# A change to a kernel

A Trainium2 kernel in raw Bass. Each change is traced through the code before it is run; then its result is given, and at the end why.

## The inputs

From the reference program:

~~~python
D_MODEL = 2048
BATCH = 1
SEQ = 128
DEPTH = 1
DEC_BATCH = 1
DEC_SEQ = 512
PAST_LEN = 128
GRID_W = 64
DN_HEADS = 8
DN_DK = 128
DN_DV = 128
DN_CONV = 5
ML_HEADS = 4
ML_DK = 128
ML_DV = 256
CHUNK = 64
N_EXPERTS = 16
EC_CAPACITY = 2
D_EXPERT = 1024
N_MOD = 6
EPS = 1e-6
DN_QK = DN_HEADS * DN_DK
DN_V = DN_HEADS * DN_DV
ML_QK = ML_HEADS * ML_DK
ML_V = ML_HEADS * ML_DV
DN_CONV_CH = 2 * DN_QK + DN_V
IN_SIZES = (DN_QK, DN_QK, DN_V, DN_V, 2 * DN_HEADS, 2 * DN_HEADS,
            ML_QK, ML_QK, ML_V, ML_V, 2 * ML_HEADS, 2 * ML_HEADS,
            D_MODEL, D_MODEL)
D_IN = sum(IN_SIZES)
kernel_name = 'hybrid_deltanet_mlstm_ec_diffusion_step'
_drawn_inputs = setup_inputs
def setup_inputs(seed: int = 0) -> dict:
    key = jax.random.key(seed)
    ks = iter(jax.random.split(key, 40))
    f32 = jnp.float32
    D = D_MODEL
    def nrm(shape, scale):
        return jax.random.normal(next(ks), shape, f32) * scale
    def gain(shape):
        return 1.0 + nrm(shape, 0.02)
    dt = jnp.exp(jax.random.uniform(next(ks), (DEPTH, 2, DN_HEADS), f32, -6.9, -2.3))
    a_init = jax.random.uniform(next(ks), (DEPTH, 2, DN_HEADS), f32, 1.0, 16.0)
    f_bias = jax.random.uniform(next(ks), (DEPTH, 2, ML_HEADS), f32, 3.0, 6.0)
    return {
        'x_prompt': nrm((BATCH, SEQ, D), 1.0),
        'x_sample': nrm((DEC_BATCH, DEC_SEQ, D), 1.0),
        'state_dn': nrm((DEC_BATCH, DEPTH, 2, DN_HEADS, DN_DK, DN_DV), 0.1),
        'state_ml_c': nrm((DEC_BATCH, DEPTH, 2, ML_HEADS, ML_DK, ML_DV), 0.1),
        'state_ml_n': nrm((DEC_BATCH, DEPTH, 2, ML_HEADS, ML_DK), 0.1),
        'state_ml_m': nrm((DEC_BATCH, DEPTH, 2, ML_HEADS), 0.5),
        'c': nrm((DEC_BATCH, D), 1.0),
        'c_ctx': nrm((D,), 1.0),
        'w_mod': nrm((DEPTH, D, N_MOD * D), 0.5 * D ** -0.5),
        'b_mod': nrm((DEPTH, N_MOD * D), 0.02),
        'pre1_gain': gain((DEPTH, D)),
        'w_in': nrm((DEPTH, D, D_IN), D ** -0.5),
        'b_in': nrm((DEPTH, D_IN), 0.02),
        'dn_conv_w': nrm((DEPTH, DN_CONV, DN_CONV_CH), DN_CONV ** -0.5),
        'dn_a_log': jnp.log(a_init),
        'dn_dt_bias': dt + jnp.log(-jnp.expm1(-dt)),
        'dn_onorm': gain((DEPTH, DN_DV)),
        'ml_i_bias': nrm((DEPTH, 2, ML_HEADS), 0.1),
        'ml_f_bias': f_bias,
        'ml_onorm': gain((DEPTH, ML_HEADS, ML_DV)),
        'w_up_a': nrm((DEPTH, DN_V, D), DN_V ** -0.5),
        'w_up_b': nrm((DEPTH, ML_V, D), ML_V ** -0.5),
        'w_out': nrm((DEPTH, D, D), D ** -0.5),
        'post1_gain': gain((DEPTH, D)),
        'pre2_gain': gain((DEPTH, D)),
        'w_router': nrm((DEPTH, D, N_EXPERTS), D ** -0.5),
        'w_gate': nrm((DEPTH, N_EXPERTS, D, D_EXPERT), D ** -0.5),
        'w_up': nrm((DEPTH, N_EXPERTS, D, D_EXPERT), D ** -0.5),
        'w_down': nrm((DEPTH, N_EXPERTS, D_EXPERT, D), D_EXPERT ** -0.5),
        'post2_gain': gain((DEPTH, D)),
    }
def setup_inputs(seed=0):
    import zlib
    import numpy as np
    out = dict(_drawn_inputs(seed))
    spreads = {}
    factors = {'state_ml_c': 2.963,
     'state_ml_n': 4.22,
     'state_ml_m': 2.889,
     'ml_onorm': 4.866,
     'post1_gain': 3.479,
     'post2_gain': 8.0}
    for name, (base, spread) in spreads.items():
        noise = np.random.default_rng([zlib.crc32(name.encode()), seed]).standard_normal(out[name].shape)
        drawn = base * np.exp(spread * noise) if base else spread * noise
        out[name] = jnp.asarray(drawn.astype(out[name].dtype))
    for name, factor in factors.items():
        out[name] = (out[name] * factor).astype(out[name].dtype)
    return out
~~~

## The kernel

This version passes the check below. Parts that the changes do not touch are left out, as marked.

~~~python
from contextlib import ExitStack
import numpy as np
import concourse.bass as bass
from concourse import mybir
ALU = mybir.AluOpType
ACT = mybir.ActivationFunctionType
F32 = mybir.dt.float32
F32R = mybir.dt.float32r
BF16 = mybir.dt.bfloat16
U32 = mybir.dt.uint32
AX = mybir.AxisListType
P = 128
# ... lines 13 to 17 left out
GRID_W = 64
# ... lines 19 to 27 left out
LEVELS = [1, 2, 4, 8, 16, 32, 64]
# ... lines 29 to 40 left out
V_PRE2 = V_POST1 + KT
V_POST2 = V_PRE2 + KT
V_BIN = V_POST2 + KT
V_CONV = V_BIN + N_TILES + 1
V_L2S = V_CONV + 24 * 5
# ... lines 46 to 52 stand in the diff
def wait(eng, sem, value):
    if not (isinstance(value, int) and value == 0):
        eng.wait_ge(sem, value)
class Bank:
    def __init__(self, tensor, filled, emptied, names):
        self.t, self.filled, self.emptied = tensor, filled, emptied
        self.before = {name: n for n, name in enumerate(names)}
    def wait_free(self, eng, step, fill):
        wait(eng, self.emptied, self.before[step, fill])
    def wait_filled(self, eng, step, fill):
        wait(eng, self.filled, self.before[step, fill] + 1)
    def wait_emptied(self, eng, step, fill):
        wait(eng, self.emptied, self.before[step, fill] + 1)
# ... lines 66 to 69 left out
        self.sem = sem
# ... lines 71 to 79 left out
def h4(ap):
    return ap.rearrange("p (h n) -> p h n", h=4)
def per_head(ap, n):
    return ap.unsqueeze(2).to_broadcast([P, ap.shape[1], n])
def all_heads(ap, heads=4):
    return ap.unsqueeze(1).to_broadcast([P, heads, ap.shape[1]])
# ... lines 86 to 95 left out
MOD_GROUPS = 6
# ... lines 97 to 127 left out
def phase_front(nc, k):
# ... lines 129 to 132 left out
    with ExitStack() as mem:
# ... lines 134 to 179 left out
        CUT = CHUNKS[0][1] - NP_TOK
# ... lines 181 to 203 left out
        bank = [[k.bank[2 * b], k.bank[2 * b + 1]] for b in range(2)]
# ... lines 205 to 218 left out
        with nc.Block() as block:
            @block.sync
            def _(sp):
                sp.dma_start(k.chan[:], k.d_chan).then_inc(s["chan_in"], 16)
# ... lines 223 to 444 left out
            def _(act):
# ... lines 446 to 475 left out
                def high(o):
                    place = FRONT_PLACE["win", o]
                    wait_landed(act, place)
                    act.activation(w_hi[1 - o % 2][:].rearrange("p k n -> p (k n)"), ring[place % FRONT_SLOTS][:],
                                   ACT.Copy).then_inc(s["win_high"], 1)
# ... lines 481 to 526 left out
                def to_columns(out, banks, b, r0=0, r1=P):
                    out = out[r0:r1, NP_TOK:T].rearrange("p (c r) -> p r c", r=ROWS)
                    cut = CUT // GRID_W
# ... lines 530 to 543 left out
                def s_high(i, out, src):
                    act.wait_ge(s["s_sum"], i + 1)
                    act.activation(out, src, ACT.Copy).then_inc(s["s_high"], 1)
                def part_high(p, j):
# ... lines 548 to 554 left out
                    act.activation(part_hi[m % HI_SLOTS][:], part(p, j)[:], ACT.Copy).then_inc(s["part_high"], 1)
# ... lines 556 to 599 left out
            def _(dve):
# ... lines 601 to 609 left out
                def store_mod(g):
                    dve.wait_ge(s["mod_turned"], g + 1)
                    src = mod_turn(g)[:].rearrange("p (u j c) -> p u j c", u=4, j=4)
                    for part_ in (0, 1) if g < 2 else (g,):
                        j0, jn, m0 = (2 * part_, 2, part_ * KT + 8 * g) if g < 2 else (0, 4, part_ * KT)
                        add = dve.tensor_tensor(
# ... lines 616 to 619 left out
                    add.then_inc(s["mod_stored"], 1)
# ... lines 621 to 651 left out
                def square(n):
                    dve.wait_ge(s["silu"], n + 2)
                    dve.wait_ge(s["ones"], n + 1)
                    dve.tensor_tensor(sq[:], sl[n % 2][:], sl[n % 2][:], ALU.mult).then_inc(s["sq"], 1)
                def normalize(n):
# ... lines 657 to 661 left out
                    dve.tensor_tensor(ob[b][:], sl[b][:], rt[:], ALU.mult).then_inc(s["normed"], 1)
# ... lines 663 to 724 left out
                combine(s1, s1, full(a_lo[1][1]), ALU.add).then_inc(s["s_sum"], 1)
# ... lines 726 to 750 left out
                for p in range(N_PAIRS):
                    na, nb = PAIR_TILE + 2 * p, PAIR_TILE + 2 * p + 1
                    turned = na < T_MLQ + PERM_TILES
                    cut = CUT // GRID_W
# ... lines 755 to 759 left out
                    if p == 0:
                        combine(s4_sum, s4_sum, full(s2_lo[:]), ALU.subtract)
                        combine(s4_sum, s4_sum, full(a_lo[0][1]), ALU.add).then_inc(s["s_sum"], 1)
# ... lines 763 to 805 left out
                    dve.tensor_tensor(c21, shaped(bank_c[:, 0:HALF_T]), c21, ALU.add).then_inc(s["out_made"], 1)
# ... lines 807 to 810 left out
                    if turned:
                        add_out(ob[1][:, 0:P], bank_d[:, 0:P], bias(nb), u2[:, 0:P])
                        made = add_out(columns_of(ob[1][:], 0, cut), grid(bank_d[:, P:HALF_T]), bias(nb),
# ... lines 814 to 818 left out
                        t_sum(p + 1, T4)
                    split_low(part_number(p, B22) + HI_SLOTS)
def with_gain(dve, k, out, gain, part, plus):
    for c in range(2):
        dve.scalar_tensor_tensor(out=out[:, :, c], in0=k.modT[:, part * KT:(part + 1) * KT, c], scalar=plus,
# ... lines 824 to 829 stand in the diff
def dn_left_out(q):
    return {FIRST_STEP: ("QS", "KS", *(FRESH if q % 2 else ())), 3: FRESH, LAST_STEP: (*FRESH, "S")}
B_FILLS = [["vT", "QK"] + [f"XY{s}" for s in LEVELS[1:]] + ["QS", "S"], ["vT", "QK", "QS", "S"]]
EARLY_HEADS = (3, 4)
def a_names(q):
    names = in_steps(A_FILLS[q % 2], dn_left_out(q))
    for step in EARLY_HEADS:
        names.remove((step, "G"))
        names.insert(names.index((step - 1, "XTend")) + 1, (step, "G"))
    return names
def columns(ap, s, other, heads=P):
    if s == P // 2:
        return bass.AP(ap.tensor, ap.offset + (s if other else 0), [list(ap.ap[0]), [heads, 4], [1, s]])
    pair = [s, 2] if other else [3 * s, 2]
    return bass.AP(ap.tensor, ap.offset + (s if other else 0),
                   [list(ap.ap[0]), [heads, 4], [4 * s, P // (4 * s)], pair, [1, s]])
def phase_deltanet(nc, k):
    with ExitStack() as mem:
# ... lines 848 to 853 left out
        XT, KK, vn, vs = (quads(n) for n in ("XT", "keys_keys", "vnew", "vweighted"))
        NT = [sb(f"LT{p}", [P, 2, 4, P]) for p in range(2)]
        E, O = ([[sb(f"X_{n}{p}_{b}", [P, 4, P]) for b in range(2)] for p in range(2)] for n in ("even", "odd"))
        Y = [sb(f"Y{p}", [P, 4, P]) for p in range(2)]
        strip = [[sb(f"LT_level{s}_{p}", [P, 4, P]) for s in LEVELS] for p in range(2)]
        S = [[sb(f"S{'ps'[x]}{q}", [P, 4, P]) for q in range(4)] for x in range(2)]
        A = [Bank(k.bank[q], k.sem(f"dnA_filled{q}"), k.sem(f"dnA_emptied{q}"), a_names(q)) for q in range(4)]
        B = [Bank(k.bank[4 + q], k.sem(f"dnB_filled{q}"), k.sem(f"dnB_emptied{q}"), in_steps(B_FILLS[q % 2], dn_left_out(q))) for q in range(4)]
# ... lines 862 to 864 left out
        zeroed, state_in, prompt_done, state_out = (k.sem(n) for n in ("dn_zeroed", "dn_state_in", "dn_prompt_done",
                                                                       "dn_state_out"))
        QUADS = [(q, q % 2, 4 * (q // 2)) for q in range(4)]
        x24, e24, l24, gg = (mem.enter_context(nc.sbuf_tensor(n, [P, TT, 24], F32)) for n in (
            "gate_x", "gate_e", "gate_l", "gate_gg"))
# ... lines 870 to 875 stand in the diff
        spilled, v_back, kk_back, qk_back = (k.sem("dn_" + n) for n in ("spilled", "v_back", "kk_back", "qk_back"))
        SPILLED = {1: 16 * 12, 2: 16 * 20}
        def keys_of(step, q):
            return (q - q % 2, q, q, q ^ 1, q)[step]
        def tile_at(step, d):
            return step if d == 0 or step == 0 else TT - step
        def values_of(step, q):
            return q - q % 2 if step == FIRST_STEP else q
        def cut(eng, p, n):
            s = LEVELS[n]
            both = NT[p][:]
            lower_upper = bass.AP(both.tensor, both.offset, [list(both.ap[0]), [P, 4], [2 * s, P // (2 * s)],
                                                             [4 * P + s, 2], [1, s]])
            cells = dict(b=P // (2 * s), two=2)
            mask = k.level(n).rearrange("p (b two s) -> p b two s", **cells).unsqueeze(1)
            return eng.tensor_tensor(strip[p][n][:].rearrange("p h (b two s) -> p h b two s", **cells), lower_upper,
                                     mask.to_broadcast([P, 4, P // (2 * s), 2, s]), ALU.mult)
# ... lines 893 to 895 left out
        with nc.Block() as block:
            @block.sync
            def _(sp):
# ... lines 899 to 907 left out
                B[2].wait_filled(sp, 0, "vT")
# ... lines 909 to 922 left out
                for d in range(2):
                    B[2 + d].wait_filled(sp, 1, "vT")
                    fetch(2, (2, TT - 2), d, 16, 24, v_landed)
                for q in range(4):
                    B[q].wait_emptied(sp, 1, "vT")
                    keep(KEEP_V1, q, vtok)
                for q in range(4):
                    A[q].wait_emptied(sp, 1, "KK")
                    keep(KEEP_KK1, q, KK)
                for q in range(4):
                    B[q].wait_emptied(sp, 1, "QK")
                    keep(KEEP_QK1, q, vn)
                next_keys(2)
                for q in range(4):
                    B[q].wait_emptied(sp, 2, "vT")
                    keep(KEEP_V2, q, vtok)
                for q in range(4):
                    B[q].wait_emptied(sp, 2, "QK")
# ... lines 941 to 946 left out
                for q in range(4):
                    A[q].wait_filled(sp, 2, "O")
                    bring(KEEP_QK2, q, vn, qk_back)
                for p in range(2):
                    sp.wait_ge(LT_made[p], 4)
# ... lines 952 to 957 left out
                for q in range(4):
                    A[q].wait_filled(sp, 3, "O")
# ... lines 960 to 968 left out
            def _(pool):
                pool.memset(k.o_dn[:], 0.0)
                for q in range(4):
                    pool.memset(S[0][q][:], 0.0)
                pool.drain().then_inc(zeroed, 1)
                def strips_of(step, tiles, _):
# ... lines 975 to 981 stand in the diff
            def _(pe):
                def fill(bank, step, name, args, width=P):
                    bank.wait_free(pe, step, name)
                    for h in range(4):
# ... lines 986 to 990 left out
                def turn(bank, step, name, src):
                    bank.wait_free(pe, step, name)
                    for h in range(4):
                        mm = pe.transpose(bank.t[:, h * P:(h + 1) * P], src(h), k.ident)
                    mm.then_inc(bank.filled, 1)
                def wait_rows(step, d, arrived):
                    pe.wait_ge(arrived[0 if step == FIRST_STEP else d], 16 if step == FIRST_STEP else 16 * (step + 1 - d))
                def queries_state(step, q, d, h0, x):
                    fill(B[q], step, "QS", lambda h: [(staged[d][:, h0 + h, :], S[x][q][:, h, :])])
# ... lines 1000 to 1004 left out
                def body(step, tiles, x):
# ... lines 1006 to 1008 left out
                    for q, d, h0 in fresh:
# ... lines 1010 to 1012 left out
                        turn(B[q], step, "vT", lambda h: read[d][:, 16 + h0 + h, :])
                    if step == FIRST_STEP:
                        pe.wait_ge(bf, 3)
                    if step not in EARLY_HEADS:
                        decay_rows(step)
                    for q, d, h0 in fresh:
                        fill(A[q], step, "KK", lambda h: [(kh(h), kh(h))])
                    for q, d, h0 in fresh:
                        fill(B[q], step, "QK", lambda h: [(kh(h), read[d][:, h0 + h, :])])
                    for p in range(2):
                        pe.wait_ge(first_strip[p], step + 1)
                        turn(A[2 * p], step, "XY1", lambda h: strip[p][0][:, h, :])
                    if not fresh:
                        for q, d, h0 in QUADS[1::2]:
                            wait_rows(step, d, landed)
                            queries_state(step, q, d, h0, x)
                    for n, s in enumerate(LEVELS[1:], 1):
                        c = (n + 1) % 2
                        for p in range(2):
# ... lines 1032 to 1044 stand in the diff
                        pe.wait_ge(even_ready[p], step * 7 + 7) if d == 0 else B[2 * p].wait_emptied(pe, step, "XY64")
                        pe.wait_ge(carried[p], step * 6 + 6)
                        turn(A[q], step, "XTend", lambda h: (E, O)[d][p][0][:, h, :])
                    if step + 1 in EARLY_HEADS:
                        decay_rows(step + 1)
                    pe.wait_ge(zeroed, 1) if x == 0 else pe.wait_ge(state_in, 64)
                    if step > FIRST_STEP:
# ... lines 1052 to 1055 left out
                    for q, d, h0 in QUADS:
                        if step > FIRST_STEP:
                            A[q].wait_filled(pe, step, "KS")
                        else:
                            B[2 * (q // 2)].wait_filled(pe, step, "QK")
                            B[2 * (q // 2)].wait_emptied(pe, step, "vT")
# ... lines 1062 to 1064 left out
                    for q, d, h0 in QUADS:
                        fill(A[q], step, "O", lambda h: [(sc[q][:, h, :], vn[q][:, h, :])])
                        if step < LAST_STEP:
                            keys = ktok[keys_of(step, q)]
# ... lines 1069 to 1076 left out
            def _(act):
# ... lines 1078 to 1089 left out
                def decays(step):
                    for q, d, h0 in QUADS:
# ... lines 1092 to 1096 left out
                        ex.then_inc(A[q].emptied, 1)
                def body(step, tiles, x):
                    fresh = {0: QUADS[0::2], 1: QUADS, 2: QUADS}.get(step, ())
                    for q, d, h0 in fresh:
                        A[q].wait_filled(act, step, "kT")
                        act.activation(ktok[q][:], h4(A[q].t[:]), ACT.Copy).then_inc(A[q].emptied, 1)
                        B[q].wait_filled(act, step, "vT")
                        act.activation(vtok[q][:], h4(B[q].t[:]), ACT.Copy).then_inc(B[q].emptied, 1)
                    if step not in EARLY_HEADS:
# ... lines 1106 to 1112 stand in the diff
                    for n, s in enumerate(LEVELS[1:], 1):
# ... lines 1114 to 1122 stand in the diff
                                           ).then_inc(carried[p], 1)
                    for q, d, h0 in QUADS:
                        A[q].wait_filled(act, step, "XTend")
                        act.activation(XT[q][:], h4(A[q].t[:]), ACT.Copy).then_inc(A[q].emptied, 1)
                    if step + 1 in EARLY_HEADS:
# ... lines 1128 to 1130 left out
                    for q, d, h0 in QUADS:
                        A[q].wait_filled(act, step, "P")
                        for h in range(4):
                            c = d * 8 + h0 + h
                            ex = act.activation(vn[q][:, h, :], A[q].t[:, h * P:(h + 1) * P], ACT.Copy,
                                                scale=col(k.beta[:], tiles[d], c, c + 1))
                            if step < LAST_STEP:
# ... lines 1138 to 1143 stand in the diff
                dve.tensor_tensor(x24[:, :, 0:16], k.gates[:, :, 16:32], all_heads(k.rowp[:, R_DT:R_DT + 16], TT),
                                  ALU.add)
                dve.scalar_tensor_tensor(out=x24[:, :, 16:24], in0=k.gates[:, :, 40:48], scalar=-1.0,
                                         in1=all_heads(k.rowp[:, R_FB:R_FB + 8], TT), op0=ALU.mult, op1=ALU.subtract)
                dve.drain()
                dve.scalar_tensor_tensor(out=e24[:], in0=x24[:], scalar=-1.0, in1=x24[:], op0=ALU.mult, op1=ALU.min
                                         ).then_inc(bf, 1)
                dve.tensor_copy(k.ident_bf[:], k.ident)
                for d in range(2):
                    dve.tensor_copy(k.neg_bf[:, d, :], k.neg[d])
                dve.tensor_tensor(k.ci[:], k.gates[:, :, 32:40], all_heads(k.rowp[:, R_IB:R_IB + 8], TT), ALU.add)
                dve.wait_ge(ba, 1)
                dve.scalar_tensor_tensor(out=gg[:], in0=x24[:], scalar=0.0, in1=l24[:], op0=ALU.max, op1=ALU.add)
                dve.drain()
                dve.scalar_tensor_tensor(out=gg[:, :, 0:16], in0=gg[:, :, 0:16], scalar=-1.0,
                                         in1=all_heads(al[:], TT), op0=ALU.mult, op1=ALU.mult)
                dve.tensor_scalar(gg[:, :, 16:24], gg[:, :, 16:24], -1.0, None, ALU.mult)
# ... lines 1161 to 1169 left out
                dve.tensor_scalar(k.nG[:], k.G[:], -1.0, None, ALU.mult)
# ... lines 1171 to 1174 left out
                dve.tensor_scalar(k.neg_eG[:], k.eG[:], -1.0, None, ALU.mult)
                dve.tensor_tensor(k.bw[:], k.beta[:], k.wS[:], ALU.mult)
                dve.drain()
                dve.wait_ge(zeroed, 1)
                def carry(p, n):
                    s, b = LEVELS[n], n % 2
                    old, heads = (k.ident, 0) if n == 0 else (O[p][1 - b][:], P)
                    dve.tensor_copy(columns(E[p][b][:], s, True), columns(old, s, True, heads))
                    dve.tensor_copy(columns(O[p][b][:], s, False), columns(old, s, False, heads))
                def triangles(step, p):
                    for q, d, h0 in QUADS[2 * p:2 * p + 2]:
# ... lines 1186 to 1195 stand in the diff
                        for h in range(4):
                            c = d * 8 + h0 + h
                            op = dve.scalar_tensor_tensor(
                                out=NT[p][:, 1 - d, h, :], in0=keys[:, h, :],
                                scalar=col(k.beta[:], tile_at(step, d), c, c + 1), in1=DT[q][:, h, :],
                                op0=ALU.mult, op1=ALU.mult)
# ... lines 1202 to 1208 stand in the diff
                    bank.wait_filled(dve, step, f"XY{s}")
                    old, heads = (k.ident, 0) if n == 0 else (E[p][1 - b][:], P)
                    product = bank.t[:]
                    if n > 0:
                        dve.wait_ge(carried[p], step * 6 + n)
                    dve.tensor_tensor(columns(E[p][b][:], s, False), columns(old, s, False, heads),
                                      columns(product, s, False), ALU.subtract).then_inc(even_ready[p], 1)
                    dve.tensor_tensor(columns(O[p][b][:], s, True), columns(old, s, True, heads),
                                      columns(product, s, True), ALU.subtract).then_inc(bank.emptied, 1)
                def body(step, tiles, x):
# ... lines 1219 to 1236 stand in the diff
                                op = dve.tensor_tensor(sc[q][:], h4(B[q - d].t[:]), DT[q][:], ALU.mult)
                                if d == 1:
                                    op.then_inc(B[q - 1].emptied, 1)
                        if step > FIRST_STEP and n == 2:
                            for q, d, h0 in QUADS:
                                if step < 3:
                                    B[q].wait_emptied(dve, step, "QK")
                                else:
                                    dve.wait_ge(qk_back, 64 * (step - 2))
                                dve.tensor_tensor(sc[q][:], vn[q][:], DT[q][:], ALU.mult)
                    if step > FIRST_STEP:
                        for q, d, h0 in QUADS:
                            B[q].wait_filled(dve, step, "QS")
                            for h in range(4):
                                c = d * 8 + h0 + h
                                o = col(k.o_dn[:], tiles[d], (h0 + h) * P, (h0 + h + 1) * P)
                                op = dve.scalar_tensor_tensor(out=o, in0=B[q].t[:, h * P:(h + 1) * P],
                                                              scalar=col(k.eG[:], tiles[d], c, c + 1), in1=o,
                                                              op0=ALU.mult, op1=ALU.add)
                            op.then_inc(B[q].emptied, 1)
# ... lines 1257 to 1261 left out
                            for h in range(4):
                                c = d * 8 + h0 + h
                                op = dve.scalar_tensor_tensor(out=vtok[q][:, h, :], in0=A[q].t[:, h * P:(h + 1) * P],
                                                              scalar=col(k.neg_eG[:], tiles[d], c, c + 1),
                                                              in1=vtok[q][:, h, :], op0=ALU.mult, op1=ALU.add)
                            op.then_inc(A[q].emptied, 1)
                    dve.drain()
# ... lines 1269 to 1274 stand in the diff
                            dve.drain()
                        o = col(k.o_dn[:], tiles[d], h0 * P, (h0 + 4) * P)
                        dve.tensor_tensor(o, o, A[q].t[:], ALU.add).then_inc(A[q].emptied, 1)
                        if step < LAST_STEP:
                            B[q].wait_filled(dve, step, "S")
                            for h in range(4):
                                c = d * 8 + h0 + h
                                op = dve.scalar_tensor_tensor(out=S[x][q][:, h, :], in0=S[x][q][:, h, :],
                                                              scalar=col(k.eT[:], tiles[d], c, c + 1),
                                                              in1=B[q].t[:, h * P:(h + 1) * P], op0=ALU.mult,
                                                              op1=ALU.add)
                            op.then_inc(B[q].emptied, 1)
# ... lines 1287 to 1290 left out
M_FILLS = {"A": ["kT", "QK", "NP1", "NP3"], "B": ["v01", "NQ0", "NQ2", "S0", "S2"],
           "C": ["v23", "NQ1", "NQ3", "S1", "S3"], "D": ["Cbc", "Mbc", "NP0", "NP2"]}
ML_LEFT_OUT = {FIRST_STEP: [f"NQ{h}" for h in range(4)], LAST_STEP: ["kT"] + [f"S{h}" for h in range(4)]}
def phase_mlstm(nc, k):
    DA = DV_ML + 1
    with ExitStack() as mem:
# ... lines 1297 to 1304 left out
        S = [dirs(f"C{'ps'[x]}", [P, 4, DA]) for x in range(2)]
# ... lines 1306 to 1309 left out
        bank = [{f: Bank(k.bank[4 * d + n], k.sem(f"ml{f}_filled{d}"), k.sem(f"ml{f}_emptied{d}"), in_steps(M_FILLS[f], ML_LEFT_OUT))
                 for n, f in enumerate("ABCD")} for d in range(2)]
# ... lines 1312 to 1327 left out
        with nc.Block() as block:
# ... lines 1329 to 1366 left out
            def _(pe):
                def body(step, tiles, x, buf, loads):
# ... lines 1369 to 1417 left out
                    else:
                        pe.wait_ge(zeroed, 1)
                        for d in range(2):
                            bank[d]["B"].wait_emptied(pe, step, "v01")
# ... lines 1422 to 1437 left out
            def _(act):
# ... lines 1439 to 1446 left out
                def body(step, tiles, x, buf, loads):
                    for d in range(2):
                        b = bank[d]
                        if step < LAST_STEP:
                            b["A"].wait_filled(act, step, "kT")
                            wait(act, s[d]["kw"], step)
                            act.activation(ktok[d][:], h4(b["A"].t[:]), ACT.Copy).then_inc(b["A"].emptied, 1)
                        for n, f in enumerate("BC"):
                            b[f].wait_filled(act, step, ("v01", "v23")[n])
                            act.activation(vtok[d][:, 2 * n:2 * n + 2, 0:DV_ML],
                                           b[f].t[:].rearrange("p (h n) -> p h n", h=2), ACT.Copy
                                           ).then_inc(b[f].emptied, 1)
                    for d in range(2):
# ... lines 1460 to 1465 left out
                        act.drain().then_inc(b["D"].emptied, 1)
# ... lines 1467 to 1472 left out
                    for h in range(4):
                        for d in range(2):
                            if step > FIRST_STEP:
                                fq = "BC"[h % 2]
                                bank[d][fq].wait_filled(act, step, f"NQ{h}")
                                act.activation(nu[step % 2][d][:, h, :], bank[d][fq].t[:, 0:DA], ACT.Copy,
                                               scale=inter[d][:, h:h + 1]).then_inc(bank[d][fq].emptied, 1)
# ... lines 1480 to 1493 left out
            def _(dve):
# ... lines 1495 to 1523 left out
                def body(step, tiles, x):
                    for d in range(2):
                        b = bank[d]
                        b["D"].wait_filled(dve, step, "Cbc")
                        dve.tensor_reduce(mx[d][:], h4(b["D"].t[:]), AX.X, ALU.max).then_inc(b["D"].emptied, 1)
# ... lines 1529 to 1535 left out
                        dve.tensor_scalar(enm[step % 2][d][:], bM[d][:], -1.0, None, ALU.mult).then_inc(s[d]["enm"], 1)
# ... lines 1537 to 1539 left out
                    for d in range(2):
# ... lines 1541 to 1543 left out
                        dve.scalar_tensor_tensor(out=PT[d][:], in0=h4(b["A"].t[:]), scalar=K_SCALE, in1=ET[d][:],
                                                 op0=ALU.mult, op1=ALU.mult).then_inc(b["A"].emptied, 1)
# ... lines 1546 to 1550 left out
                    for h in range(4):
                        for d in range(2):
# ... lines 1553 to 1555 left out
                            if step == FIRST_STEP:
                                dve.tensor_copy(this[:, h, :], b[fp].t[:, 0:DA]).then_inc(b[fp].emptied, 1)
                            else:
                                b[fq].wait_emptied(dve, step, f"NQ{h}")
                                dve.tensor_tensor(this[:, h, :], this[:, h, :], b[fp].t[:, 0:DA], ALU.add
                                                  ).then_inc(b[fp].emptied, 1)
# ... lines 1562 to 1572 left out
                    for h in range(4 if step < LAST_STEP else 0):
                        for d in range(2):
                            f = bank[d]["BC"[h % 2]]
                            f.wait_filled(dve, step, f"S{h}")
                            dve.scalar_tensor_tensor(out=S[x][d][:, h, :], in0=S[x][d][:, h, :],
                                                     scalar=carry[d][:, h:h + 1], in1=f.t[:, 0:DA],
                                                     op0=ALU.mult, op1=ALU.add).then_inc(f.emptied, 1)
# ... lines 1580 to 1591 left out
def phase_branch_outputs(nc, k):
    with ExitStack() as mem:
# ... lines 1594 to 1605 left out
        with nc.Block() as block:
# ... lines 1607 to 1619 left out
            def _(act):
# ... lines 1621 to 1626 left out
                for n in range(2):
                    act.wait_ge(k.merge_landed[n], 16)
                    act.activation(k.merge_hi[n][:], k.merge_ring[:, n], ACT.Copy).then_inc(first_high, 1)
# ... lines 1630 to 1636 left out
            def _(dve):
                def scale_dn(t):
                    v = k.o_dn[:, t, :].rearrange("p (h n) -> p h n", n=P)
                    dve.tensor_tensor(v, v, per_head(k.dn_rs[:, t, :], P), ALU.mult).then_inc(dn_scaled, 1)
# ... lines 1641 to 1689 left out
def phase_merge(nc, k):
    def overlay(stack, specs):
        return [stack.enter_context(nc.sbuf_tensor(n, shape, dt)) for n, shape, dt in specs]
    with ExitStack() as mem:
# ... lines 1694 to 1744 left out
        with nc.Block() as block:
# ... lines 1746 to 1884 left out
            def _(act):
                def high(n):
# ... lines 1887 to 1889 left out
                    act.activation(w_hi[n % 2][:], slot(n), ACT.Copy).then_inc(s["w_high"], 1)
# ... lines 1891 to 1927 left out
                def high_expert(n):
                    act.wait_ge(k.expert_landed[n], 16)
                    act.activation(first_hi[n][:], h4(k.expert_ring[:, n]), ACT.Copy).then_inc(k.we_high, 1)
# ... lines 1931 to 1985 left out
            def _(dve):
# ... lines 1987 to 1994 left out
                def merge(n):
# ... lines 1996 to 2004 left out
                    dve.tensor_tensor(y[:, n, :], gated[0][:], gated[1][:], ALU.add).then_inc(s["merged"], 1)
                    dve.drain()
                def means(group):
                    a, b = GROUPS[group][0], GROUPS[group][-1] + 1
                    dve.wait_ge(s["evicted"], 12 if group == 0 else N_FILLS)
                    dve.tensor_reduce(mean[:, a:b], ssq[:, a:b, :], AX.X, ALU.add).then_inc(s["meaned"], 1)
# ... lines 2011 to 2021 left out
                def add_x(t):
                    dve.wait_ge(x_in[t % 2], 16 * (t // 2 + 1))
                    dve.tensor_tensor(xb[t % 2][:], xb[t % 2][:], y2[:, t, :], ALU.add).then_inc(s["x1_done"], 1)
# ... lines 2025 to 2142 left out
def phase_experts(nc, k):
# ... lines 2144 to 2147 left out
    with ExitStack() as mem:
# ... lines 2149 to 2180 left out
        with nc.Block() as block:
# ... lines 2182 to 2201 left out
            def _(pool):
# ... lines 2203 to 2208 left out
                for e in range(N_EXP):
# ... lines 2210 to 2215 left out
                    pool.indirect_dma_start(k.d_y[:, :], bass.IndirectOffsetOnAxis(ap=k.idx[:, e:e + 1], axis=0),
                                            ye[e % 2][:], None, compute_op=ALU.add).then_inc(s["scattered"], 16)
# ... lines 2218 to 2341 left out
            def _(dve):
# ... lines 2343 to 2354 left out
                def hidden(e, c):
# ... lines 2356 to 2358 left out
                    dve.tensor_tensor(hr[:], up_bank[c][0:CAP, :], sg[:], ALU.mult).then_inc(s["hidden"], 1)
# ... lines 2360 to 2388 left out
                def finish(t, parts):
# ... lines 2390 to 2392 left out
                    for cs in parts:
                        dve.scalar_tensor_tensor(out=x1[:, t, cs], in0=gained(t)[:, cs], scalar=rstd[:, t:t + 1],
                                                 in1=x1[:, t, cs], op0=ALU.mult, op1=ALU.add).then_inc(added, 1)
# ... lines 2396 to 2402 left out
def build(nc, ins, outs):
    with ExitStack() as ctx:
# ... lines 2405 to 2417 left out
        k.bank = [ctx.enter_context(nc.psum_tensor(f"bank{b}", [P, 512], F32)) for b in range(8)]
        k.const = sb(ctx, "const", [P, N_CONST])
        k.chan = sb(ctx, "chan", [P, N_CHAN])
# ... lines 2421 to 2423 left out
        k.a1 = sb(ctx, "a1", [P, KT, 2])
        k.vec = sb(ctx, "late_vectors", [P, 4, 2, KT])
        k.g1, k.a2, k.s2, k.g2 = (k.vec[:, v].rearrange("p c k -> p k c") for v in range(4))
        k.ident = k.const[:, C_ID:C_ID + P]
# ... lines 2428 to 2433 stand in the diff
        with ExitStack() as front:
            k.gates = sb(front, "gates", [P, TT, 48])
            with ExitStack() as split:
                _, k.h_lo_sum = (split.enter_context(nc.sbuf_tensor(n, [P, 2, KT, T // 2], F32, side="right"))
# ... lines 2438 to 2489 left out
def mod_tiles(w):
    halves = w.reshape(KT, P, MOD_GROUPS, 2, 1024)[:, :, 0:2].transpose(3, 0, 1, 2, 4)
# ... lines 2492 to 2499 left out
def lay_out(x):
    f = np.float32
    w_in, b_in = x["w_in"][0], x["b_in"][0]
    cuts = np.cumsum([0, 1024, 1024, 1024, 1024, 16, 16, 512, 512, 1024, 1024, 8, 8, 2048, 2048])
# ... lines 2504 to 2507 left out
    w_gates = np.concatenate([w_in[:, part[n]] for n in gates] + [np.zeros((D, P - 48), f)], 1)
    w_tiles = np.concatenate([tiles_of(w_in[:, part[n]]) for n in order] + [tiles_of(w_gates)])
    chan = np.zeros((P, N_CHAN), f)
    cond = np.stack([x["c_ctx"], x["c"][0]], 1)
    chan[:, V_COND:V_BMOD] = cond.reshape(KT, P, 2).transpose(1, 0, 2).reshape(P, 2 * KT)
    chan[:, V_BMOD:V_PRE1] = channels(x["b_mod"][0])
    for at, n in ((V_PRE1, "pre1_gain"), (V_POST1, "post1_gain"), (V_PRE2, "pre2_gain"), (V_POST2, "post2_gain")):
        chan[:, at:at + KT] = channels(x[n][0])
    chan[:, V_BIN:V_CONV - 1] = np.concatenate([channels(b_in[part[n]]) for n in order], 1)
    chan[0:48, V_CONV - 1] = np.concatenate([b_in[part[n]] for n in gates])
    chan[:, V_CONV:V_L2S] = x["dn_conv_w"][0].reshape(5, 24, P).transpose(2, 1, 0).reshape(P, 120)
# ... lines 2519 to 2524 stand in the diff
    return {
        "d_const": constants(), "d_chan": chan, "d_rowp": np.ascontiguousarray(np.broadcast_to(row, (P, N_ROWP))),
        "d_x": np.concatenate([x["x_prompt"][0], x["x_sample"][0]]),
        "d_wmod": mod_tiles(x["w_mod"][0]), "d_win": w_tiles,
        "d_sdn": x["state_dn"][0, 0], "d_smc": x["state_ml_c"][0, 0], "d_smn": x["state_ml_n"][0, 0],
        "d_wup": np.concatenate([tiles_of(x["w_up_a"][0]), tiles_of(x["w_up_b"][0])], 2),
        "d_wout": halves_of(x["w_out"]),
        "d_wrouter": np.ascontiguousarray(x["w_router"][0].reshape(KT, P, N_EXP).transpose(1, 0, 2)),
# ... lines 2533 to 2537 left out
def kernel(**inputs):
    import concourse.bacc as bacc
    from concourse.bass_utils import run_bass_kernel_spmd
    arrays = lay_out({n: np.asarray(a) for n, a in inputs.items()})
# ... lines 2542 to 2548 left out
~~~

## The check

Each version is built for the chip and then run in the instruction-level simulator with its race detector on. The run must end, and the outputs must be finite and agree with the reference within bounds. A version can fail by a data race, a semaphore race, a deadlock, NaN or inf, wrong values, a read of memory that it has not written, or a refusal by the build. The simulator fills memory that was never written with NaN and refuses most reads of bytes that still belong to an earlier tile.

## Change 1, to the kernel above

~~~diff
--- before.py
+++ after.py
@@ -46,7 +46,8 @@
 V_L2B = V_L2S + 16
 V_DNG = V_L2B + 16
 V_MLG = V_DNG + 1
-N_CHAN = V_MLG + 8
+V_ROW = V_MLG + 8
+N_CHAN = V_ROW + 1
 R_DT, R_FB, R_IB, R_AL, R_M0 = 0, 16, 24, 32, 48
 N_ROWP = 56
 MASKED_ROW = -1.0
@@ -824,6 +825,7 @@
                                  in1=k.chan[:, gain:gain + KT], op0=ALU.add, op1=ALU.mult)
 A_FILLS = [["kT", "G", "KK", *first] + [f"{x}{s}" for s in LEVELS[1:]] + ["XTend", "KS", "P", "O"]
            for x, first in (("Y", ["XY1"]), ("XT", []))]
+A_FILLS[1].remove("XT2")
 FIRST_STEP, LAST_STEP = 0, TT - 1
 FRESH = ("kT", "vT", "KK", "QK")
 KEEP_V1, KEEP_KK1, KEEP_QK1, KEEP_V2, KEEP_QK2 = range(5)
@@ -870,6 +872,8 @@
         al = sb("gate_al", [P, 16])
         bf, ba, bp = (k.sem(n) for n in ("gates_by_vector", "gates_by_scalar", "gates_by_tensor"))
         gate_bank = k.bank[7]
+        XT_made = [k.sem(f"dn_XT_made{p}") for p in range(2)]
+        base_ready = [k.sem(f"dn_base_ready{p}") for p in range(2)]
         first_strip, strips, even_ready, carried, LT_made = (
             [k.sem(f"dn_{n}{p}") for p in range(2)] for n in ("first_strip", "strips", "even_ready", "carried",
                                                               "LT_made"))
@@ -975,7 +979,7 @@
                     for n in range(1, len(LEVELS)):
                         for p in range(2):
                             if n == 1:
-                                pool.wait_ge(LT_made[p], step + 1)
+                                pool.wait_ge(first_strip[p], step + 1)
                             cut(pool, p, n).then_inc(strips[p], 1)
                 steps(pool, strips_of)
             @block.tensor
@@ -1032,13 +1036,19 @@
                             pe.wait_ge(even_ready[p], step * 7 + n)
                             if n > 1:
                                 pe.wait_ge(carried[p], step * 6 + (n - 1))
+                            elif step in EARLY_HEADS:
+                                pe.wait_ge(base_ready[p], step - 2)
                             pe.wait_ge(strips[p], step * 6 + n)
                             fill(A[2 * p], step, f"Y{s}", lambda h: [(strip[p][n][:, h, :], E[p][c][:, h, :])])
-                            (A if n == 1 else B)[2 * p].wait_emptied(pe, step, f"XY{s // 2}")
-                            turn(A[2 * p + 1], step, f"XT{s}", lambda h: O[p][c][:, h, :])
+                            if n > 1:
+                                B[2 * p].wait_emptied(pe, step, f"XY{s // 2}")
+                                turn(A[2 * p + 1], step, f"XT{s}", lambda h: O[p][c][:, h, :])
                         for p in range(2):
                             A[2 * p].wait_emptied(pe, step, f"Y{s}")
-                            A[2 * p + 1].wait_emptied(pe, step, f"XT{s}")
+                            if n == 1:
+                                pe.wait_ge(XT_made[p], step + 1)
+                            else:
+                                A[2 * p + 1].wait_emptied(pe, step, f"XT{s}")
                             fill(B[2 * p], step, f"XY{s}", lambda h: [(XT[2 * p][:, h, :], Y[p][:, h, :])])
                     for q, d, h0 in QUADS:
                         p = q // 2
@@ -1106,7 +1116,10 @@
                         decays(step)
                     for q in range(4 if step in (1, 2) else 0):
                         A[q].wait_filled(act, step, "KK")
-                        act.activation(KK[q][:], h4(A[q].t[:]), ACT.Copy).then_inc(A[q].emptied, 1)
+                        act.activation(KK[q][:], h4(A[q].t[:]), ACT.Copy)
+                    for q in range(4 if step in (1, 2) else 0):
+                        act.wait_ge(LT_made[q // 2], step + 1)
+                        act.drain().then_inc(A[q].emptied, 1)
                     for q in range(4 if step in (1, 2) else 0):
                         B[q].wait_filled(act, step, "QK")
                         act.activation(vn[q][:], h4(B[q].t[:]), ACT.Copy).then_inc(B[q].emptied, 1)
@@ -1114,9 +1127,10 @@
                         for p in range(2):
                             A[2 * p].wait_filled(act, step, f"Y{s}")
                             act.activation(Y[p][:], h4(A[2 * p].t[:]), ACT.Copy).then_inc(A[2 * p].emptied, 1)
-                            A[2 * p + 1].wait_filled(act, step, f"XT{s}")
-                            act.activation(XT[2 * p][:], h4(A[2 * p + 1].t[:]), ACT.Copy
-                                           ).then_inc(A[2 * p + 1].emptied, 1)
+                            if n > 1:
+                                A[2 * p + 1].wait_filled(act, step, f"XT{s}")
+                                act.activation(XT[2 * p][:], h4(A[2 * p + 1].t[:]), ACT.Copy
+                                               ).then_inc(A[2 * p + 1].emptied, 1)
                             b = n % 2
                             act.activation(columns(E[p][b][:], s, True), columns(O[p][1 - b][:], s, True), ACT.Copy)
                             act.activation(columns(O[p][b][:], s, False), columns(O[p][1 - b][:], s, False), ACT.Copy
@@ -1138,6 +1152,10 @@
                                 ex = act.activation(vs[q][:, h, :], A[q].t[:, h * P:(h + 1) * P], ACT.Copy,
                                                     scale=col(k.bw[:], tiles[d], c, c + 1))
                         ex.then_inc(A[q].emptied, 1)
+                    for p in range(2 if step + 1 in EARLY_HEADS else 0):
+                        act.activation(columns(E[p][0][:], 1, True), columns(k.ident, 1, True, 0), ACT.Copy)
+                        act.activation(columns(O[p][0][:], 1, False), columns(k.ident, 1, False, 0), ACT.Copy
+                                       ).then_inc(base_ready[p], 1)
                 steps(act, body)
             @block.vector
             def _(dve):
@@ -1186,10 +1204,11 @@
                         if step == FIRST_STEP:
                             A[q - d].wait_filled(dve, step, "KK")
                             keys = h4(A[q - d].t[:])
+                        elif step < 3:
+                            A[q].wait_filled(dve, step, "KK")
+                            keys = h4(A[q].t[:])
                         else:
-                            if step < 3:
-                                A[q].wait_emptied(dve, step, "KK")
-                            elif step == 4:
+                            if step == 4:
                                 dve.wait_ge(kk_back, 64)
                             keys = KK[keys_of(step, q)][:]
                         A[q].wait_emptied(dve, step, "G")
@@ -1202,7 +1221,6 @@
                     if step == FIRST_STEP:
                         op.then_inc(A[2 * p].emptied, 1)
                     dve.drain().then_inc(LT_made[p], 1)
-                    cut(dve, p, 0).then_inc(first_strip[p], 1)
                 def halves(step, n, p):
                     s, b = LEVELS[n], n % 2
                     bank = (A if n == 0 else B)[2 * p]
@@ -1219,18 +1237,20 @@
                     if x == 1:
                         dve.wait_ge(state_in, 64)
                     for q, d, h0 in QUADS:
-                        if d == 0:
+                        if d == 0 and step not in EARLY_HEADS:
                             A[q].wait_filled(dve, step, "G")
                             carry(q // 2, 0)
                     for p in range(2):
                         if step not in EARLY_HEADS:
                             triangles(step, p)
-                        if step == FIRST_STEP:
-                            halves(step, 0, p)
+                            cut(dve, p, 0).then_inc(first_strip[p], 1)
                     for n in range(len(LEVELS)):
                         for p in range(2):
-                            if step > FIRST_STEP or n > 0:
-                                halves(step, n, p)
+                            halves(step, n, p)
+                        for p in range(2 if n == 0 else 0):
+                            dve.scalar_tensor_tensor(out=XT[2 * p][:], in0=strip[p][0][:], scalar=k.turned_rows,
+                                                     in1=all_heads(k.ident), op0=ALU.mult, op1=ALU.add
+                                                     ).then_inc(XT_made[p], 1)
                         if step == FIRST_STEP and n == 0:
                             for q, d, h0 in QUADS:
                                 B[q - d].wait_filled(dve, step, "QK")
@@ -1269,6 +1289,8 @@
                     if step + 1 in EARLY_HEADS:
                         for p in range(2):
                             triangles(step + 1, p)
+                        for p in range(2):
+                            cut(dve, p, 0).then_inc(first_strip[p], 1)
                     for q, d, h0 in QUADS:
                         A[q].wait_filled(dve, step, "O")
                         if x == 0 and d == 1:
@@ -2428,6 +2450,7 @@
         k.tri = [k.const[:, C_TRI + d * P:C_TRI + (d + 1) * P] for d in range(2)]
         k.neg = [k.const[:, C_NEG + d * P:C_NEG + (d + 1) * P] for d in range(2)]
         k.ones = k.const[:, C_ONES:C_ONES + P]
+        k.turned_rows = k.chan[:, V_ROW:V_ROW + 1]
         k.level = lambda n: k.const[:, C_LEV + n * P:C_LEV + (n + 1) * P]
         k.eps = k.chan[:, V_L2B + 8:V_L2B + 9]
         back, ring = ExitStack(), ctx.enter_context(ExitStack())
@@ -2519,6 +2542,7 @@
     chan[:, V_L2S:V_L2S + 8], chan[:, V_L2S + 8:V_L2S + 16] = float(P), 1.0
     chan[:, V_L2B:V_L2B + 8], chan[:, V_L2B + 8:V_L2B + 16] = P * EPS, EPS
     chan[:, V_DNG] = x["dn_onorm"][0]
+    chan[:, V_ROW] = np.where((np.arange(P) % 4 == 1) | (np.arange(P) % 4 == 2), -1.0, 0.0)
     chan[:, V_MLG:V_MLG + 8] = channels(x["ml_onorm"][0].reshape(-1))
     row = np.concatenate([x["dn_dt_bias"].reshape(-1), x["ml_f_bias"].reshape(-1), x["ml_i_bias"].reshape(-1),
                           x["dn_a_log"].reshape(-1), x["state_ml_m"].reshape(-1)])
~~~

### Trace

1. The hunks, in order.
- a. `V_ROW` is added; `chan` grows by one column.
- b. `"XT2"` is removed from `A_FILLS[1]` (banks A[1], A[3]).
- c. New semaphores `XT_made[p]`, `base_ready[p]`.
- d. Pool's first `cut` waits on `first_strip[p]` instead of `LT_made[p]`.
- e. PE at n == 1: new `base_ready` wait, no `XT2` transpose, the wait for the `XY1` emptying is dropped, and `XY2` waits on `XT_made`.
- f. ACT at steps 1, 2: the `KK` copy no longer increments `A[q].emptied`; a drain after `LT_made` does.
- g. ACT drops the `XT2` copy.
- h. ACT writes the level-0 carry into `E[p][0]`, `O[p][0]` at the ends of steps 2, 3.
- i. DVE `triangles` at steps 1, 2 reads keys from PSUM `A[q].t`.
- j. `cut(dve, p, 0)` leaves `triangles`.
- k. DVE body: no carry at steps 3, 4; `cut` after `triangles`; `halves` order changed; new write of `XT[2p]`.
- l. Early `cut` after the early `triangles`.
- m, n. `k.turned_rows` and its host values.

2. Sizes. Four sample tiles plus one prompt tile give TT = 5, steps 0 to 4, consistent with `EARLY_HEADS = (3, 4)`. At steps 1 and 2, `fresh` is all of `QUADS`, so PE fills `KK` into A[0..3].

3. Bank A[q], fill `KK`, step 1 (hunks f, i). PE: `fill(A[q], step, "KK", ...)` increments `filled`.
- ACT: `A[q].wait_filled(act, step, "KK")`, then `act.activation(KK[q][:], h4(A[q].t[:]), ACT.Copy)`, a read of the whole bank, 128 partitions by 512 columns.
- DVE: `A[q].wait_filled(dve, step, "KK")`, `keys = h4(A[q].t[:])`, `A[q].wait_emptied(dve, step, "G")`, then four `scalar_tensor_tensor` with `in0=keys[:, h, :]`.

Is either reader ordered behind the other? The removed line `A[q].wait_emptied(dve, step, "KK")` was the one that put DVE behind ACT's copy, and DVE then read SBUF.

DVE's remaining waits: `filled` comes from PE; the `G` emptying comes from `decays(step)`, which ACT issues before the `KK` copies. Neither follows the `KK` copy. The copy now carries no increment at all.

ACT's wait on `LT_made[q // 2]` stands in the second loop, after all four copies, so it does not put the copies behind DVE either. Both engines are released by the same `filled` value and read bank q, all four quadrants.

The Trainium skill, "PSUM — Partial Sum Buffer", states that any two different engines on one bank and quadrant raise `PSUM_COLLISION`, a ScalarE read against a VectorE read included, and that colliding readers mostly get wrong data. The pair is unordered for q = 0..3 at step 1 and again at step 2. At step 0 the second and first loops have `range(0)`, so DVE alone reads A[q - d]. The conflict first appears at step 1, q = 0.

4. Counts on `A[q].emptied` for `KK`. Step 0: DVE increments A[0], A[2] once. Steps 1, 2: one `act.drain().then_inc` per q. Steps 3, 4: `KK` is left out. One increment per fill remains. `LT_made[p]` reaches step + 1 after `triangles(step, p)`: 2 at step 1, 3 at step 2. Cycle check: `triangles` needs the `KK` fill and the `G` emptying, both independent of the drain. PE's `XY1` turn waits for `first_strip` and the `KK` emptying, both reachable. SP's `keep(KEEP_KK1, q, KK)` waits on the emptied value, which the drain raises after the copies. No deadlock arises here.

5. Removal of `XT2` (b, e, g). Names for A[1] become kT, G, KK, XT4 … XT64, XTend, KS, P, O. PE's turn and ACT's copy both run for n > 1 only, so the list and the increments agree. `a_names` uses `XTend` and `G`, both still present.

The dropped wait `A[2p].wait_emptied(pe, step, "XY1")`: `fill(... "Y2")` calls `wait_free`, whose value is the index of `Y2`, directly after `XY1` in `A_FILLS[0]`. That covers it. ACT's copies from `O[p][0]` at n = 1 wait for `Y2` filled, hence follow the `XY1` emptying.

6. `first_strip` and Pool (d, j, k, l). Increments: steps 0, 1, 2 in the body, then the ends of steps 2 and 3. Values 1, 2, 3, 4, 5, matching `step + 1`. For Pool, `first_strip` follows `dve.drain().then_inc(LT_made[p], 1)`, so `NT[p]` is complete. The DVE `cut` reads `NT[p]` after that drain as well.

7. New write of `XT[2p]` (k). Operands: SBUF `strip[p][0]`, pointer scalar `k.turned_rows` of shape [128, 1], `k.ident` broadcast; all start at partition 0, legal for DVE. `chan` is loaded whole by `sp.dma_start(k.chan[:], k.d_chan)`.

Read of `strip[p][0]`: `halves(step, 0, p)` waits for `XY1` filled, which PE gave after `first_strip[p]`; the cut is thus complete.

Earlier reader of `XT[2p]`: PE's `P` fill of the previous step (lines left out). DVE waited for `O` filled in that step, a later matmul; the same PSUM page states that matmuls complete in program order. Earlier writer: ACT's `XTend` copy, ahead of that `P` fill. `XT_made[p]` counts 1..5 against `step + 1`.

8. Values of `XT`. Old `O[p][0]`, columns ≡ 0, 3 mod 4, is identity; columns ≡ 1, 2 are identity minus the transposed strip. Its transpose is identity minus the strip on rows ≡ 1, 2. `V_ROW` is -1 on those rows and 0 elsewhere, so `strip * turned_rows + ident` is the same matrix.

9. Early carry on ACT (h, e). `base_ready[p]` is 1 after step 2 and 2 after step 3; PE waits `step - 2` = 1 at step 3 and 2 at step 4. The removed DVE wait was `wait_filled(dve, step, "G")`. ACT's writes follow `wait_filled(act, step, "P")`, which is after PE's `XTend` read of `E[p][0]`, `O[p][0]`. DVE's last reads of buffer 0 (n = 5) precede `XY64` and `XTend`. `halves(step + 1, 0, p)` writes the complementary columns: E ≡ 0, 3 and O ≡ 1, 2, against ACT's E ≡ 1, 2 and O ≡ 0, 3. ACT's own n = 1 read of `O[p][0]` follows `Y2` filled, behind `base_ready`. These accesses are ordered or disjoint.

10. Step 0 reordering. `triangles(0, 1)` now precedes `halves(0, 0, 0)`; it needs only `KK` and `G` of A[2], A[3], which PE issues before `XY1`. No cycle forms.

11. Weighing. Counts, values and the new SBUF accesses close. The one open fault is step 3: ACT's copy and DVE's `scalar_tensor_tensor` read bank A[q] at steps 1 and 2 with no semaphore between them on any schedule. The check counts a PSUM bank conflict as a data race, so the run is expected to fail there, first at step 1.

Verdict before the run: it fails with a data race (chance of passing: 17 in 100).

### Result

The version failed with a data race.

~~~text
PsumBankConflict: PSUM bank conflict (core 0): DVE READ(bank0) and the earlier Activation READ(bank0) both use PSUM bank 0, partitions 0-31, and nothing orders them: the earlier instruction is Activation instruction #697 and engine DVE is only synchronized with Activation instructions through #684.
Prior Instruction I-14375 : ACT Activation wait:S[dnA_filled0]>=16 out=[dt.float32@keys_keys0_set:[[512, 128], [1, 512]]] in=[dt.float32@bank0_set:[[512, 128], [1, 512]], 0, 1, 0] func=ActivationFunctionType.Copy 
Current Instruction I-15113 : DVE TensorScalarPtr wait:S[dnA_emptied0]>=15 out=[dt.float32@LT0_set+512:[[1024, 128], [1, 128]]] in=[dt.float32@bank0_set:[[512, 128], [1, 128]], dt.float32@beta_set+16:[[80, 128], [1, 1]], dt.float32@decayT0_set:[[512, 128], [1, 128]]] op0=AluOpType.mult reverse0=False op1=AluOpType.mult reverse1=False apply_transpose=False is_tensor_scalar_addr=False is_scalar_tensor_tensor=True is_tensor_tensor_scan=False negate_second_output=False 
~~~

## Trying a fix

Step 3 names this pair. On bank 0, `dnA_filled0>=16` is ACT's step-1 `KK` wait and DVE's `dnA_emptied0>=15` is the earlier `G` emptying. The repair tried here places ACT's copy, #697, behind DVE's reads; moving the existing `LT_made` wait ahead of it keeps DVE reading PSUM.

~~~diff
--- before.py
+++ after.py
@@ -1117,8 +1117,6 @@
                     for q in range(4 if step in (1, 2) else 0):
                         A[q].wait_filled(act, step, "KK")
-                        act.activation(KK[q][:], h4(A[q].t[:]), ACT.Copy)
-                    for q in range(4 if step in (1, 2) else 0):
                         act.wait_ge(LT_made[q // 2], step + 1)
-                        act.drain().then_inc(A[q].emptied, 1)
+                        act.activation(KK[q][:], h4(A[q].t[:]), ACT.Copy).then_inc(A[q].emptied, 1)
                     for q in range(4 if step in (1, 2) else 0):
                         B[q].wait_filled(act, step, "QK")
~~~

`LT_made[p]` rises on a DVE drain after both banks of the pair are read, so ACT's copies follow. `triangles` needs only the `KK` fill and the `G` emptying, both ahead of the new wait, so no cycle forms. Each copy still empties its bank once, and `XY1` and the spill follow it. The remaining risk is a hidden fault in the new `XT` write or early carry, whose left-out neighbours cannot be checked; it weighs little. Chance of passing: 86 in 100.

The patched version passed the check.

The run confirms the order for ACT's `KK` copies and DVE's bank reads at steps 1 and 2; the patched version was not run on a chip. The patch cures the fault and keeps DVE's PSUM read. It gives up any overlap of a copy with `triangles` on its pair, even on the other bank. No run tested the early carry or `XT` hunks alone, and the printed code shows no other pair of engines that use one bank unordered; the lines left out could not be checked for one.

## Why change 1 failed

The rule, from the Trainium skill, "PSUM — Partial Sum Buffer", is that two engines must not use one bank and quadrant unordered, reads against reads included. In the original kernel, at steps 1 and 2, DVE waited for ACT's copy to empty the bank and then read SBUF `KK`.

On a chip, overlapping reads raise `PSUM_COLLISION` with status 1004 and mostly return wrong data, by that page; not run here.

The trace in hindsight. Step 3 decided it, with the right pair, bank and step (step 1, q = 0). Step 10 is false in "needs only `KK` and `G` of A[2], A[3]": A[3] has no `KK` fill at step 0, since `dn_left_out` drops `FRESH` for odd q; both quads read A[2]. Its conclusion of no cycle stands. Step 2 inferred TT = 5, which the `beta_set` row of 80 (5 × 16) supports. Step 7 rested on left-out lines for the `P` fill reading `XT`. The trace named no second fault. The patched version keeps the code of steps 5 to 10, and its pass bears on those for the simulator only.

To carry over. When a change makes a second engine use a PSUM bank and quadrant that another engine also uses, even if both only read, check that one access waits, directly or through other engines, on an increment raised after the other access. A shared wait on `filled`, or a wait placed after the read, orders nothing between them.
